# A change to a kernel

A Trainium2 kernel in raw Bass. Each change is traced through the code before it is run; then its result is given, and at the end why.

## The inputs

From the reference program:

~~~python
D_MODEL = 2048
BATCH = 1
SEQ = 256
DEPTH = 1
DEC_BATCH = 8
DEC_SEQ = 8
PAST_LEN = 2048
PAGE_SIZE = 128
D_MIX = 2 * D_MODEL
D_SSM = D_MIX // 2
D_CONV = D_MIX - D_SSM
SSD_HEAD_DIM = 64
SSD_HEADS = D_SSM // SSD_HEAD_DIM
SSD_GROUPS = 4
SSD_REP = SSD_HEADS // SSD_GROUPS
SSD_STATE = 128
SSD_CONV_W = 4
SSD_CHUNK = 128
D_XBC = D_SSM + 2 * SSD_GROUPS * SSD_STATE
CONF_CONV_W = 31
D_FF = 4 * D_MODEL
Z_END = D_SSM
XBC_END = Z_END + D_XBC
DT_END = XBC_END + SSD_HEADS
N_IN = DT_END + 2 * D_CONV
EPS = 1e-6
kernel_name = "hymba_ssd_conformer_sandwich_decoder_step"
_drawn_inputs = setup_inputs
def setup_inputs(seed: int = 0) -> dict:
    key = jax.random.key(seed)
    ks = jax.random.split(key, 24)
    nrm = lambda k, s, sc: jax.random.normal(k, s, jnp.float32) * sc
    dt0 = jnp.exp(jax.random.uniform(ks[8], (DEPTH, SSD_HEADS), jnp.float32) * (math.log(0.1) - math.log(0.001)) + math.log(0.001))
    dt_bias = dt0 + jnp.log(-jnp.expm1(-dt0))
    a_log = jnp.log(jax.random.uniform(ks[9], (DEPTH, SSD_HEADS), jnp.float32, 1.0, 16.0))
    return {
        "x_prompt": nrm(ks[0], (BATCH, SEQ, D_MODEL), 1.0),
        "x_sample": nrm(ks[1], (DEC_BATCH, DEC_SEQ, D_MODEL), 1.0),
        "state_ssm": nrm(ks[2], (DEPTH, DEC_BATCH, SSD_HEADS, SSD_HEAD_DIM, SSD_STATE), 0.3),
        "state_ssd_conv": nrm(ks[3], (DEPTH, DEC_BATCH, SSD_CONV_W - 1, D_XBC), 1.0),
        "state_conformer_conv": nrm(ks[4], (DEPTH, DEC_BATCH, CONF_CONV_W - 1, D_CONV), 0.5),
        "w_in": nrm(ks[5], (DEPTH, D_MODEL, N_IN), D_MODEL ** -0.5),
        "ssd_conv_w": nrm(ks[6], (DEPTH, SSD_CONV_W, D_XBC), SSD_CONV_W ** -0.5),
        "ssd_conv_b": nrm(ks[7], (DEPTH, D_XBC), 0.02),
        "dt_bias": dt_bias,
        "a_log": a_log,
        "d_skip": 1.0 + nrm(ks[10], (DEPTH, SSD_HEADS), 0.1),
        "ssd_norm_w": 1.0 + nrm(ks[11], (DEPTH, D_SSM), 0.05),
        "conf_conv_w": nrm(ks[12], (DEPTH, CONF_CONV_W, D_CONV), CONF_CONV_W ** -0.5),
        "conf_conv_b": nrm(ks[13], (DEPTH, D_CONV), 0.02),
        "conf_norm_w": 1.0 + nrm(ks[14], (DEPTH, D_CONV), 0.05),
        "conf_norm_b": nrm(ks[15], (DEPTH, D_CONV), 0.02),
        "w_out": nrm(ks[16], (DEPTH, D_MIX, D_MODEL), D_MIX ** -0.5),
        "norm_pre_mix": 1.0 + nrm(ks[17], (DEPTH, D_MODEL), 0.05),
        "norm_post_mix": 1.0 + nrm(ks[18], (DEPTH, D_MODEL), 0.05),
        "norm_pre_mlp": 1.0 + nrm(ks[19], (DEPTH, D_MODEL), 0.05),
        "norm_post_mlp": 1.0 + nrm(ks[20], (DEPTH, D_MODEL), 0.05),
        "w_up": nrm(ks[21], (DEPTH, D_MODEL, D_FF), D_MODEL ** -0.5),
        "w_down": nrm(ks[22], (DEPTH, D_FF, D_MODEL), D_FF ** -0.5),
    }
def setup_inputs(seed=0):
    import zlib
    import numpy as np
    out = dict(_drawn_inputs(seed))
    spreads = {}
    factors = {'conf_conv_b': 3.335, 'conf_norm_b': 6.93}
    for name, (base, spread) in spreads.items():
        noise = np.random.default_rng([zlib.crc32(name.encode()), seed]).standard_normal(out[name].shape)
        drawn = base * np.exp(spread * noise) if base else spread * noise
        out[name] = __import__('jax').numpy.asarray(drawn.astype(out[name].dtype))
    for name, factor in factors.items():
        out[name] = (out[name] * factor).astype(out[name].dtype)
    return out
~~~

## The kernel

This version passes the check below. Parts that the changes do not touch are left out, as marked.

~~~python
from contextlib import ExitStack
import numpy as np
import concourse.bass as bass
from concourse import mybir
F32 = mybir.dt.float32
F32R = mybir.dt.float32r
BF16 = mybir.dt.bfloat16
ALU = mybir.AluOpType
ACT = mybir.ActivationFunctionType
ds = bass.ds
P = 128
D = 2048
NT = D // P
SEQ = 256
NB, DS = 8, 8
TOK = SEQ + NB * DS
HEADS, HD, GROUPS, STATE = 32, 64, 4, 128
D_XBC = D + 2 * GROUPS * STATE
NX = D_XBC // P
# ... lines 20 to 24 left out
PEXT = HALO + SEQ
SEXT = HALO + DS
VLEN = PEXT + NB * SEXT
XPEXT = XHALO + SEQ
XSEXT = XHALO + DS
XLEN = XPEXT + NB * XSEXT
VNEW = HALO + NB * DS
# ... lines 32 to 59 left out
def build(nc, x_prompt, x_sample, state_ssm, state_ssd_conv, state_conf, w_in, ssd_conv_w, ssd_conv_b,
# ... lines 61 to 63 left out
    with ExitStack() as ctx:
# ... lines 65 to 87 left out
        xb = place("xb", [P, NX, TOK], at=ar + NT * VLEN)
# ... lines 89 to 109 left out
        h0t = place("h0t", [P, NB, P], at=sc + 2816)
# ... lines 111 to 163 left out
        hts = place("hts", [P, P], at=sm + 3904)
        ysum = place("ysum", [P, TOK], at=sm + 4032)
        gss = place("gss", [P, GROUPS, TOK], at=sm + 4352)
# ... lines 167 to 180 left out
        ps = ctx.enter_context(nc.psum_tensor("ps", [P, 8, 512], F32))
# ... lines 182 to 222 left out
        h0_trans, h0t_ready, pstart_done, hts_ready = (
            sem("h0_trans"), sem("h0t_ready"), sem("pstart_done"), sem("hts_ready"))
# ... lines 225 to 264 left out
        def _(sp):
            sp.dma_start(xn[0:NB * DS, 2, :], x_sample.rearrange("b s d -> (b s) d")).then_inc(x_in[2], 16)
# ... lines 267 to 344 left out
        def _(pool):
# ... lines 346 to 365 left out
            third = seqs(mtri[:, SEQ:TOK])
            v = st.inc(pool.affine_select(out=third, in_=third, compare_op=ALU.is_ge, fill=0.0, base=64,
                                          pattern=[[DS, NB], [1, DS]], channel_multiplier=-1))
            pool.wait_ge(pool_step, v)
            pool.affine_select(out=third, in_=third, compare_op=ALU.is_ge, fill=0.0, base=-64,
                               pattern=[[-DS, NB], [0, DS]], channel_multiplier=1)
# ... lines 372 to 376 left out
            v = st.inc(pool.affine_select(out=blk[:], in_=blk[:], compare_op=ALU.is_ge, fill=0.0, base=-64,
                                          pattern=[[-DS, NB]], channel_multiplier=1))
            pool.wait_ge(pool_step, v)
            pool.affine_select(out=blk[:], in_=blk[:], compare_op=ALU.is_ge, fill=0.0, base=64 + DS - 1,
                               pattern=[[DS, NB]], channel_multiplier=-1).then_inc(consts, 1)
# ... lines 382 to 394 left out
            def gather_v(i):
# ... lines 396 to 399 left out
                pool.tensor_copy(vst[:, :, 0:HALO], v_prompt(2 * i, 2, SEQ, PEXT))
# ... lines 401 to 403 left out
            def store_v(i):
                pool.wait_ge(vtok_ready, i + 1)
                pool.dma_start(p_cc[0, 0, :, ds(256 * i, 256)], vtok[0:HALO, :]).then_inc(vout, 16)
                pool.dma_start(s_cc[0, :, HALO - DS:HALO, ds(256 * i, 256)], vtok[HALO:VNEW, :]
                               ).then_inc(vout, 16)
            def sum_tile(j):
# ... lines 410 to 412 left out
                pool.tensor_tensor(msum[:, 0:SEQ], msum[:, 0:SEQ], vx[:, j, 0:SEQ], ALU.add)
                st.inc(pool.tensor_tensor(seqs(msum[:, SEQ:TOK]), seqs(msum[:, SEQ:TOK]),
                                          v_sample1(j, 0, DS), ALU.add))
# ... lines 416 to 441 left out
            pool.dma_start(s_cc[0, :, 0:HALO - DS, :], state_conf[0, :, DS:HALO, :]).then_inc(old_rows, 16)
# ... lines 443 to 552 left out
        def _(act):
# ... lines 554 to 557 left out
            def split(pair, kq, width=256):
# ... lines 559 to 561 left out
                act.activation(whi[:, kq, :, 0:width], raw[:, kq, :, 0:width], ACT.Copy).then_inc(hi_done, 1)
# ... lines 563 to 567 left out
            for r, c in enumerate((2, 0, 1)):
                n = P if c < 2 else NB * DS
# ... lines 570 to 577 left out
                if r == 0:
                    act.wait_ge(pmx_trans, 1)
                    act.activation(pmx[:], ps[:, 4, 480:480 + NT], ACT.Copy).then_inc(pmx_done, 1)
# ... lines 581 to 585 left out
            def first_halves(h):
                if h == 0:
                    act.wait_ge(raw_ready[0], 16)
                act.activation(whi[:, 0, 2 * h:2 * h + 2, :], raw[:, 0, 2 * h:2 * h + 2, :], ACT.Copy
                               ).then_inc(first_hi if h == 0 else hi_done, 1)
            def x_hi(t):
                act.activation(ahi[:, t, :], ps[:, 4 + t % 4, 0:TOK], ACT.Copy, scale=pmx[:, t:t + 1]
                               ).then_inc(ahi_done, 1)
            def x_keep(t):
                act.activation(xt0[:, t, :], ps[:, 4 + t % 4, 0:TOK], ACT.Copy).then_inc(x_copied, 1)
# ... lines 596 to 615 left out
            def conv_states(batch):
                act.wait_ge(xt_stored, 16)
                act.wait_ge(dt_mm, 1)
                for t in range(2 * batch, 2 * batch + 2):
                    act.wait_ge(cst_trans, t + 1)
                    act.activation(v_sample1(t, 0, HALO), ps[:, 7 - 3 * (t % 2), 0:NB * HALO].rearrange(
                        "p (b j) -> p b j", b=NB), ACT.Copy).then_inc(cst_done, 1)
            def xconv_states(h):
                act.wait_ge(sst_trans, h + 1)
                act.activation(xs[:, 12 * h:12 * h + 12, :], ps[:, 5, 0:288].rearrange("p (t r) -> p t r", t=12),
                               ACT.Copy).then_inc(sst_done, 1)
            def dt_part(c):
# ... lines 628 to 640 left out
                if c == 7:
                    act.wait_ge(dt_trans, 1)
                    act.activation(tcol[:], ps[:, 4, 0:288].rearrange("p (c r) -> p c r", c=3), ACT.Copy
# ... lines 644 to 649 left out
            def v_rows(i):
# ... lines 651 to 653 left out
                act.activation(vtok[:], ps[0:VNEW, 5, 0:256], ACT.Copy).then_inc(vtok_ready, 1)
            def conv_begin(j):
# ... lines 656 to 658 left out
                act.activation(vacc()[:, 0:SEQ], vx[:, j, k:k + SEQ], ACT.Identity, scale=w, bias=b)
                act.activation(seqs(vacc()[:, SEQ:TOK]), v_sample1(j, k, k + DS), ACT.Identity, scale=w,
# ... lines 661 to 686 left out
            act.activation(par[:, :, R_CONV:R_CONV + TAPS].rearrange("p t r -> p r t"),
                           ps[:, 5, 0:TAPS * NT].rearrange("p (r t) -> p r t", t=NT), ACT.Copy)
            act.activation(par[:, :, R_VEC:NROW].rearrange("p t r -> p r t"),
                           ps[:, 6, 0:P].rearrange("p (r t) -> p r t", t=NT), ACT.Copy)
            act.activation(sw[:].rearrange("p t r -> p r t"),
                           ps[:, 6, P:P + (XTAPS + 1) * NX].rearrange("p (r t) -> p r t", t=NX), ACT.Copy
                           ).then_inc(par_done, 1)
            act.wait_ge(dt_mm, 1)
            act.activation(dsum[:], ps[:, 4, 0:TOK], ACT.Copy).then_inc(dt_copied, 1)
# ... lines 696 to 699 left out
            def xbc_evac(i, p):
# ... lines 701 to 706 left out
                act.activation(buf[:, :, :, 0:XHALO],
                               xs[:, ds(4 * i + 2 * p, 2), :].rearrange("p n (b j) -> p n b j", b=NB), ACT.Copy)
                act.activation(xe[:, p, :, XHALO:XPEXT], ps[:, 2 * p:2 * p + 2, 0:SEQ], ACT.Copy)
                act.activation(buf[:, :, :, XHALO:XSEXT],
                               ps[:, 2 * p:2 * p + 2, SEQ:TOK].rearrange("p n (b j) -> p n b j", b=NB),
                               ACT.Copy).then_inc(read_act, 1)
# ... lines 713 to 718 left out
            def xbc_silu(i, p):
                act.wait_ge(xconv_done, 2 * i + p + 1)
                for n in range(2):
                    t = 4 * i + 2 * p + n
                    act.activation(xb[:, t, 0:SEQ], xacc(n)[:, 0:SEQ], ACT.Silu)
                    last = act.activation(seqs(xb[:, t, SEQ:TOK]), seqs(xacc(n)[:, XPEXT:XLEN])[:, :, 0:DS],
                                          ACT.Silu)
                last.then_inc(xb_done, 1)
            def x_rows(i):
# ... lines 728 to 730 left out
                act.activation(xtok[:], ps[0:XNEW, 5, :], ACT.Copy).then_inc(xtok_ready, 1)
# ... lines 732 to 769 left out
            def square_group(gg):
                act.wait_ge(cent_done, gg + 1)
                if gg == 3:
                    act.wait_ge(sq_added, 1)
                buf = sqb[gg if gg < 3 else 1]
                act.activation(buf[:, :, 0:SEQ], v_prompt(4 * gg, 4, 0, SEQ), ACT.Square)
                for n in range(4):
                    last = act.activation(seqs(buf[:, n, SEQ:TOK]), v_sample1(4 * gg + n, 0, DS), ACT.Square)
                last.then_inc(sq_ready, 1)
            z(0)
            with act.Fori(1, 3) as i:
                z(i)
            def conf_silu(gg):
                act.wait_ge(cn_done, gg + 1)
                for t in range(4 * gg, 4 * gg + 4):
                    w, b = par[:, t, R_NW:R_NW + 1], par[:, t, R_NB:R_NB + 1]
                    tile = cf[:, t, :]
                    last = act.activation(tile, tile, ACT.Silu, bias=b, scale=w)
                last.then_inc(silu_done, 1)
            act.wait_ge(vout, 2 * 16 * 8)
            act.wait_ge(xout, 2 * 16 * 6)
            for c in range(8):
                ahead(Q_Z, 3, c)
                if c == 2:
                    square_group(0)
                    square_group(1)
                if c == 3:
                    square_group(2)
                    square_group(3)
                    expect_root()
                if c == 5:
                    act.wait_ge(sq_used, 1)
                    root(rb[:], ps[:, 5, 0:TOK])
                if c == 6:
                    z_silu(3, 0)
            conf_silu(0)
            conf_silu(1)
            z_silu(3, 1)
            conf_silu(2)
            def b_rows(transposed):
                act.activation(bts[64:P, :], transposed, ACT.Copy)
                act.activation(bthi[64:P, :], transposed, ACT.Copy).then_inc(bts_ready, 1)
            def b_masked(i):
                act.wait_ge(bts_ready, i)
                for b in range(NB):
                    last = act.activation(bq[i % 2][64:P, b, :], bts[64:P, :], ACT.Copy, scale=blk[64:P, b:b + 1])
                last.then_inc(bq_ready, 1)
            def b_low(i):
                act.wait_ge(btlo_done, i)
                for b in range(NB):
                    own = slice(64 + 32 * (b // 4), 96 + 32 * (b // 4))
                    last = act.activation(bq[i % 2][32:64, b, :], btlo[own, :], ACT.Copy, scale=blk[own, b:b + 1])
                last.then_inc(bq_ready, 1)
            def b_high(i):
                act.wait_ge(bq_ready, 3 * i - 2)
                for h in range(2):
                    own = slice(64 + 32 * h, 96 + 32 * h)
                    last = act.activation(bq[i % 2][0:32, 4 * h:4 * h + 4, :],
                                          bq[i % 2][own, 4 * h:4 * h + 4, :].bitcast(F32), ACT.Copy)
                last.then_inc(bq_ready, 1)
            def load_h0(T, slot):
                act.dma_start(h0[:, slot], state_ssm[0].rearrange("b (t e) p n -> (e p) t b n", e=2)[:, T]
                              ).then_inc(h0_in[slot], 16)
            def store_h(T):
                act.wait_ge(hnew_done, T + 1)
                act.dma_start(s_ssm[0].rearrange("b (t e) p n -> (e p) t b n", e=2)[:, T], hout[:]
                              ).then_inc(hout_out, 16)
# ... lines 837 to 849 stand in the diff
                act.wait_ge(gn_mm, g + 1)
                act.activation(gss[:, g, :], ps[:, 5, 0:TOK], ACT.Copy).then_inc(gn_kept, 1)
            def gate_root(g):
                act.wait_ge(gn_kept, g + 1)
                act.activation(gss[:, g, :], gss[:, g, :], ACT.Sqrt, bias=eps[:, 0:1], scale=float(GROUPS)
                               ).then_inc(rooted, 1)
            def gate_hi(g):
                act.wait_ge(gn_done, g + 1)
                for t in range(4 * g, 4 * g + 4):
                    act.activation(ghi[:, t, :], zg[:, t, :], ACT.Copy, scale=par[:, t, R_SSD:R_SSD + 1]
                                   ).then_inc(ghi_done, 1)
            def wc(i, final=False):
                for j in range(4):
                    T = 4 * i + j
                    first = isinstance(i, int) and i == 0 and j == 0
                    ahead(Q_WC, i, 2 * j)
                    if not first:
                        ahead(Q_WC, i, 2 * j + 1)
                    if j == 0:
                        act.wait_ge(bt_trans, i + 1)
                        act.activation(btok[:], ps[:, 4, 0:384].rearrange("p (c n) -> p c n", c=3), ACT.Copy
                                       ).then_inc(btok_ready, 1)
                    if first:
# ... lines 873 to 879 stand in the diff
                        for h in range(2):
                            act.activation(xq[h][64:P, :], xdd[64:P, 2, :], ACT.Copy).then_inc(xhi_done, 1)
                    act.wait_ge(h0_trans, T + 1)
                    act.activation(h0t[:, 0:4, :], ps[:, 6, :].rearrange("p (b n) -> p b n", b=4), ACT.Copy)
                    act.activation(h0t[:, 4:8, :], ps[:, 7, :].rearrange("p (b n) -> p b n", b=4), ACT.Copy
                                   ).then_inc(h0t_ready, 1)
                    if i:
                        act.wait_ge(xhi_done, 2 * T - 6)
                        for h in range(2):
                            last = act.activation(xq[h][32:64, :], xdd[64 + 32 * h:96 + 32 * h, 2, :], ACT.Copy)
                        last.then_inc(xq_ready, 1)
                    if not first:
                        act.wait_ge(hnew_done, T)
                    if not (final and j == 3):
                        load_h0(T + 1, (j + 1) % 2)
                    if j == 0 and i >= 2:
                        gate_hi(i - 2)
                    if j == 1 and i >= 1:
# ... lines 898 to 910 stand in the diff
                    if j % 2:
                        p = j // 2
                        act.wait_ge(weights_used, 4 * (Q_WC + 2 * i + p) + 4)
                        act.activation(mix[:, ds(4 * i + 2 * p, 2), :], gemm_bank(0), ACT.Copy
                                       ).then_inc(read_act, 1)
                    if j == 1 and i >= 1:
                        gate_root(i - 1)
                    if j == 2 and i < 3:
                        b_masked(i + 1)
                    if j == 3 and i < 3:
                        b_low(i + 1)
                        b_high(i + 1)
                    store_h(T)
            act.wait_ge(dt_ready, 1)
            act.wait_ge(xb_done, 12)
            act.wait_ge(msum_done, 1)
            load_h0(0, 0)
            act.wait_ge(cn_done, 4)
            for i in range(3):
                wc(i)
            wc(3, final=True)
            ahead(Q_WS, 0, 0)
            gate_hi(2)
            for c in range(1, 4):
                ahead(Q_WS, 0, c)
            gate_keep(3)
            gate_root(3)
            ahead(Q_WS, 0, 4)
            gate_hi(3)
            for c in range(5, 8):
                ahead(Q_WS, 0, c)
            with act.Fori(1, 4) as i:
                for c in range(8):
                    ahead(Q_WS, i, c)
            expect_root()
            ahead(Q_MLP, 0, 0)
            for n in range(2):
                act.wait_ge(mix_last, n + 1)
                act.activation(sqm[:, n, :], mix[:, NT - 2 + n, :], ACT.Square).then_inc(sqm_done, 1)
            act.wait_ge(rms_mm, 1)
            root(q1[:], ps[:, 4, 0:TOK])
            ahead(Q_MLP, 0, 1)
            def square_x1(g):
                act.activation(sqx[:, 4 * g:4 * g + 4, :], mix[:, 4 * g:4 * g + 4, :], ACT.Square
                               ).then_inc(sqx_done, 1)
            for t in range(NT):
                act.wait_ge(xp_done, t + 1)
                act.activation(ahi[:, t, :], mix[:, t, :], ACT.Copy, scale=par[:, t, R_PREMLP:R_PREMLP + 1]
                               ).then_inc(ahi_done, 1)
                if t % 4 == 3:
                    square_x1(t // 4)
                if t in (5, 6, 9, 10):
                    ahead(Q_MLP, 0, {5: 2, 6: 3, 9: 4, 10: 5}[t])
            act.wait_ge(hout_out, 16 * NT)
            act.wait_ge(pst_out, 16 * NT)
            def hidden(q, i, p):
                n = 8 * q + 2 * i + p
                act.wait_ge(rh_done, n + 1)
                act.activation(hs[:], rh[:], ACT.Square).then_inc(hs_done, 1)
                act.wait_ge(hs_done, n + 1)
                act.activation(hhi[:, ds(4 * i + 2 * p, 2), :], hs[:], ACT.Copy).then_inc(hhi_done, 1)
            def up(q, i, c0=0):
                for c in range(c0, 8):
                    ahead(q_up(q), i, c)
                    if c % 4 == 3:
                        hidden(q, i, c // 4)
            def scaled(t):
                act.activation(yw[t // 12][:, t % 12, :], ya[:, t, :], ACT.Copy,
                               scale=par[:, t, R_POSTMLP:R_POSTMLP + 1]).then_inc(yw_done, 1)
            def keep_rows(g):
                act.wait_ge(x1_trans, g + 1)
                act.activation(yo[:, 0:2, 512 * g:512 * g + 512], ps[:, 4:6, :], ACT.Copy)
                rows, col = slice(64 * (g % 2), 64 * (g % 2) + 64), 1024 * (g // 2)
                act.activation(yo[rows, 2, col:col + 512], ps[0:64, 6, :], ACT.Copy).then_inc(x1_rows, 1)
# ... lines 985 to 997 left out
            def down(q, i, last=False):
                for c in range(8):
                    if not (last and c >= 6):
                        ahead(q_down(q), i, c)
                    if c % 4 == 3 and isinstance(q, int) and q == 0:
                        p = c // 4
                        act.wait_ge(weights_used, 4 * (q_down(q) + 2 * i + p) + 4)
                        act.activation(ya[:, ds(4 * i + 2 * p, 2), :], gemm_bank(p), ACT.Copy
# ... lines 1006 to 1037 left out
            for k, (g, c) in enumerate(OUT_BLOCKS):
                if c == 1:
                    act.wait_ge(out_done, k + 1)
                    act.dma_start(y_prompt[0, P:SEQ, 512 * g:512 * g + 512], yo[:, 1, 512 * g:512 * g + 512]
# ... lines 1042 to 1050 left out
        def _(dve):
# ... lines 1052 to 1061 left out
            dve.memset(xn[NB * DS:P, 2, :], 0.0).then_inc(xs_done, 1)
# ... lines 1063 to 1066 left out
            for r, c in enumerate((2, 0, 1)):
                n = P if c < 2 else NB * DS
# ... lines 1069 to 1117 left out
            def dt_part(c):
                if c == 0:
# ... lines 1120 to 1127 left out
                    chain(dve.memset(seqs(hw[:, CUM, SEQ:TOK])[:, :, 0:1], 0.0))
# ... lines 1129 to 1139 left out
                if c == 3:
# ... lines 1141 to 1152 left out
                    dve.tensor_tensor(seqs(hw[:, DL, SEQ:TOK]),
                                      seqs(hw[:, E, SEQ:TOK])[:, :, DS - 1:DS].to_broadcast([HEADS, NB, DS]),
                                      seqs(hw[:, E, SEQ:TOK]), ALU.subtract).then_inc(dt_dve, 1)
# ... lines 1156 to 1174 left out
            def make_v(i):
                dve.wait_ge(weights_used, 8 if isinstance(i, int) and i == 0 else 4 * (Q_GLU + 2 * i + 1) + 4)
                dve.wait_ge(read_act, i + 1)
                dve.tensor_tensor(v_prompt(2 * i, 2, HALO, PEXT), ps[:, 2:4, 0:SEQ], sg[:, :, 0:SEQ], ALU.mult)
                for n in range(2):
                    last = dve.tensor_tensor(v_sample1(2 * i + n, HALO, SEXT), seqs(ps[:, 2 + n, SEQ:TOK]),
                                             seqs(sg[:, n, SEQ:TOK]), ALU.mult)
# ... lines 1182 to 1185 left out
            def conv(j, c):
# ... lines 1187 to 1190 left out
                acc = (vacc()[:, 0:SEQ], seqs(vacc()[:, SEQ:TOK]))
                for k in range(CUTS[c] - 1, CUTS[c + 1] - 1, -1):
                    src = (vx[:, j, k:k + SEQ], v_sample1(j, k, k + DS))
# ... lines 1194 to 1266 left out
            row_p = row[:, 0:SEQ].unsqueeze(1).to_broadcast([P, 4, SEQ])
            row_s = seqs(row[:, SEQ:TOK]).unsqueeze(1).to_broadcast([P, 4, NB, DS])
            def center(gg):
                v = v_prompt(4 * gg, 4, 0, SEQ)
                dve.tensor_tensor(v, v, row_p, ALU.subtract)
                v = v_sample(4 * gg, 4, 0, DS)
                dve.tensor_tensor(v, v, row_s, ALU.subtract).then_inc(cent_done, 1)
            def normalize(gg):
                dve.wait_ge(weights_used, 4 * (Q_WC - 1) + gg + 1)
                out = cf[:, 4 * gg:4 * gg + 4, :]
                dve.tensor_tensor(out[:, :, 0:SEQ], v_prompt(4 * gg, 4, 0, SEQ), row_p, ALU.mult)
                dve.tensor_tensor(out[:, :, SEQ:TOK].rearrange("p n (b j) -> p n b j", b=NB),
                                  v_sample(4 * gg, 4, 0, DS), row_s, ALU.mult).then_inc(cn_done, 1)
# ... lines 1280 to 1301 left out
            dve.wait_ge(rooted, 2)
            dve.reciprocal(row, rb[:]).then_inc(var_root, 1)
            dve.wait_ge(var_root, 1)
            normalize(0)
            normalize(1)
            ahead(Q_Z, 3, 7)
            conf_act(0)
            normalize(2)
            normalize(3)
            conf_act(1)
            xt3 = ps[:, 4, 0:384].rearrange("p (c h d) -> p c h d", c=3, h=2)
            def gate_scale(g):
                dve.wait_ge(rooted, 3 + g)
                dve.reciprocal(gss[:, g, :], gss[:, g, :]).then_inc(gn_root, 1)
            def gate_mult(g):
                dve.wait_ge(gn_root, g + 1)
                dve.tensor_tensor(zg[:, 4 * g:4 * g + 4, :], zg[:, 4 * g:4 * g + 4, :],
                                  gss[:, g, :].unsqueeze(1).to_broadcast([P, 4, TOK]), ALU.mult
                                  ).then_inc(gn_done, 1)
            def gate_lo(g):
                for t in range(4 * g, 4 * g + 4):
                    dve.wait_ge(ghi_done, t + 1)
                    dve.scalar_tensor_tensor(out=glo[:, t, :], in0=zg[:, t, :], scalar=par[:, t, R_SSD:R_SSD + 1],
                                             in1=ghi[:, t, :].bitcast(F32), op0=ALU.mult, op1=ALU.subtract
                                             ).then_inc(gact_ready, 1)
            def b_lowest(i):
                dve.wait_ge(bts_ready, i)
                dve.tensor_tensor(btlo[64:P, :], bts[64:P, :], bthi[64:P, :].bitcast(F32), ALU.subtract
                                  ).then_inc(btlo_done, 1)
            def wc(i):
                for j in range(4):
                    T = 4 * i + j
                    first = isinstance(i, int) and i == 0 and j == 0
                    if not first:
                        ahead(Q_WC, i, 2 * j)
                    dve.wait_ge(xtile_trans, T + 1)
                    if not first:
                        dve.wait_ge(y_done, T)
                    dve.tensor_tensor(xd[:].rearrange("p c (h d) -> p c h d", h=2), xt3,
                                      tcol[:, :, ds(HEADS + 2 * T, 2)].unsqueeze(3).to_broadcast([P, 3, 2, HD]),
                                      ALU.mult)
                    dve.tensor_tensor(xdd[:].rearrange("p c (h d) -> p c h d", h=2), xt3,
                                      tcol[:, :, ds(2 * HEADS + 2 * T, 2)].unsqueeze(3).to_broadcast([P, 3, 2, HD]),
                                      ALU.mult).then_inc(xd_ready, 1)
                    cb = ps[:, 2, 0:TOK]
                    if j == 0:
                        dve.wait_ge(cb_done, i + 1)
                        dve.tensor_tensor(cb, cb, mtri[:], ALU.mult).then_inc(cb_masked, 1)
                        dve.wait_ge(cb_masked, i + 1)
                    if first:
                        conf_act(2)
                    dve.wait_ge(exp_done, 2 * T + 1)
                    dve.tensor_tensor(wgt[:, 0, :], cb, wgt[:, 0, :], ALU.mult).then_inc(mixw_done, 1)
                    if i:
                        dve.wait_ge(xhi_done, 2 * T - 6)
                        for h in range(2):
                            own = slice(64 + 32 * h, 96 + 32 * h)
                            last = dve.tensor_tensor(xq[h][0:32, :], xdd[own, 2, :], xq[h][own, :].bitcast(F32),
                                                     ALU.subtract)
                        last.then_inc(xq_ready, 1)
                    if j == 2 and i < 3:
                        b_lowest(i + 1)
                    if first:
                        dve.wait_ge(btok_ready, i + 1)
                        dve.tensor_tensor(bm[:], btok[:, 2, :].unsqueeze(1).to_broadcast([P, NB, P]),
                                          blk[:].unsqueeze(2).to_broadcast([P, NB, P]), ALU.mult
# ... lines 1368 to 1373 stand in the diff
                    dve.wait_ge(exp_done, 2 * T + 2)
                    dve.tensor_tensor(wgt[:, 1, :], cb, wgt[:, 1, :], ALU.mult).then_inc(mixw_done, 1)
# ... lines 1376 to 1383 stand in the diff
                        dve.wait_ge(hout_out, 16 * T)
                        dve.wait_ge(pst_out, 16 * T)
                    v = st.inc(dve.tensor_scalar(s0s[:], ps[:, 4, 0:P], ecb[:, P - 1:P], None, ALU.mult))
                    dve.wait_ge(dve_step, v)
                    dve.tensor_tensor(pst[:], ps[:, 4, P:2 * P], s0s[:], ALU.add).then_inc(pst_done, 1)
                    for b in range(NB):
                        col = P + DS * b + DS - 1
                        last = dve.scalar_tensor_tensor(
                            out=hout[:, b, :], in0=h0[:, j % 2, b, :], scalar=ecb[:, col:col + 1],
                            in1=ps[:, 6 + b // 4, (b % 4) * P:(b % 4 + 1) * P], op0=ALU.mult, op1=ALU.add)
                    last.then_inc(hnew_done, 1)
                    dve.wait_ge(y_done, T + 1)
                    v1 = st.inc(dve.tensor_tensor(yoff[:], ps[:, 5, TOK:512], ecb[:], ALU.mult))
                    v2 = st.inc(dve.scalar_tensor_tensor(
                        out=ysum[:], in0=xb[:, T, :], scalar=par[:, T, R_DSKIP:R_DSKIP + 1],
                        in1=ps[:, 5, 0:TOK], op0=ALU.mult, op1=ALU.add))
                    dve.wait_ge(dve_step, v2)
                    dve.tensor_tensor(ysum[:, P:TOK], ysum[:, P:TOK], yoff[:], ALU.add).then_inc(y_read, 1)
                    dve.wait_ge(y_read, T + 1)
                    dve.tensor_tensor(zg[:, T, :], ysum[:], zg[:, T, :], ALU.mult).then_inc(g_done, 1)
                    dve.wait_ge(g_done, T + 1)
            dve.wait_ge(dt_ready, 1)
            dve.wait_ge(read_act, 28)
            for i in range(4):
                wc(i)
            def first_ws():
                ahead(Q_WS, 0, 0)
                gate_lo(2)
                for c in range(1, 4):
                    ahead(Q_WS, 0, c)
                gate_scale(3)
                gate_mult(3)
                ahead(Q_WS, 0, 4)
                gate_lo(3)
                for c in range(5, 8):
                    ahead(Q_WS, 0, c)
                dve.wait_ge(hout_out, 16 * NT)
                for c in range(3):
                    last = dve.tensor_scalar(diag[:, c, :], ident[:], sx[:, c:c + 1], None, ALU.mult)
                last.then_inc(sdiag_done, 1)
                for p in range(2):
                    dve.wait_ge(weights_used, 4 * Q_WS + 7 + p)
                    m = mix[:, 2 * p:2 * p + 2, :]
                    dve.tensor_tensor(m, gemm_bank(p), m, ALU.add).then_inc(read_dve, 1)
            def scale_x(g):
                x = xr[:, 4 * g:4 * g + 4, :]
                dve.tensor_tensor(x, x, ps[:, 5, 0:TOK].unsqueeze(1).to_broadcast([P, 4, TOK]), ALU.mult
                                  ).then_inc(q1s_done, 1)
            def ws(i, last=False, scale_from=None):
                for c in range(8):
                    ahead(Q_WS, i, c)
                    if scale_from is not None and c in (1, 5):
                        scale_x(scale_from + c // 4)
                    if c % 4 == 3:
                        p = c // 4
                        if not (last and p):
                            dve.wait_ge(weights_used, 4 * (Q_WS + 2 * i + p) + 4)
                        if last and p:
                            for n in range(2):
                                dve.wait_ge(*((mix_tile, 1) if n == 0 else (weights_used, 4 * (Q_WS + 7) + 4)))
                                m = mix[:, NT - 2 + n, :]
                                ins = dve.tensor_tensor(m, ps[:, 2 + n, 0:TOK], m, ALU.add)
                                ins.then_inc(mix_last, 1)
                            dve.sem_inc(read_dve, 1)
                        else:
# ... lines 1449 to 1586 left out
        def _(pe):
# ... lines 1588 to 1667 left out
            for k in range(NT):
                own = slice(HEADS * (k % 4), HEADS * (k % 4) + HEADS)
# ... lines 1670 to 1781 left out
            def scan_front(i, j):
                T = 4 * i + j
                first = isinstance(i, int) and i == 0 and j == 0
                if j == 0:
                    if not first:
                        pe.wait_ge(pst_done, T)
                        pe.wait_ge(hts_ready, T)
# ... lines 1789 to 1792 left out
                    for c, off in enumerate((0, P, TOK - P)):
                        last = pe.transpose(ps[:, 4, c * P:(c + 1) * P], xb[:, NT + i, off:off + P], ident[:])
                    last.then_inc(bt_trans, 1)
                    for c, off in enumerate((0, P, TOK - P)):
                        hi = min((c + 1) * P, TOK)
                        last = pe.matmul(ps[:, 2, c * P:hi], xb[:, NT + i, off:off + P], xb[:, NT + GROUPS + i, c * P:hi],
                                         start=True, stop=True)
                    last.then_inc(cb_done, 1)
                    pe.wait_ge(btok_ready, i + 1)
                else:
                    pe.wait_ge(pst_done, T)
                for c, off in enumerate((0, P, TOK - P)):
                    last = pe.transpose(ps[:, 4, c * P:(c + 1) * P], xb[:, T, off:off + P], ident[:])
                last.then_inc(xtile_trans, 1)
                if j == 2 and i < 3:
                    pe.wait_ge(bts_ready, i + 1)
                segment(T, 0, first)
                pe.wait_ge(h0_in[j % 2], 16 * (2 * i + j // 2 + 1))
                if not first:
                    pe.wait_ge(hnew_done, T)
                for b in range(NB):
                    last = pe.transpose(ps[:, 6 + b // 4, (b % 4) * P:(b % 4 + 1) * P], h0[:, j % 2, b, :],
                                        ident[:])
                last.then_inc(h0_trans, 1)
                if j == 1 and i:
                    gate_mean(i - 1)
            def gate_mean(g):
                pe.wait_ge(gss_done, g + 1)
                pe.wait_ge(y_read, 4 * g + 5 if g < 3 else NT)
                pe.matmul(ps[:, 5, 0:TOK], mean1[:], gss[:, g, :], start=True, stop=True).then_inc(gn_mm, 1)
            def segment(T, e, first):
                if not (first and e == 0):
                    pe.wait_ge(exp_done, 2 * T + e)
                pe.matmul(ps[:, 3, 0:TOK], sel[:, ds(2 * T + e, 1)].to_broadcast([P, P]), cum3[:],
                          start=True, stop=True).then_inc(seg_done, 1)
            def within():
                for c in range(3):
                    lo, hi = c * P, min((c + 1) * P, TOK)
                    for e in range(2):
                        last = pe.matmul(ps[e * HD:(e + 1) * HD, 5, lo:hi], xd[:, c, e * HD:(e + 1) * HD],
                                         wgt[:, e, lo:hi], start=True, stop=True)
                return last
            def scan_back(i, j):
                T = 4 * i + j
                first = isinstance(i, int) and i == 0 and j == 0
                if j == 1 and i < 3:
                    pe.wait_ge(exp_done, 2 * T + 1)
                    pe.transpose(ps[:, 3, TOK:448], xb[:, NT + i + 1, TOK - P:TOK], ident[:]).then_inc(bts_trans, 1)
                segment(T, 1, first)
                if not first:
                    pe.wait_ge(ecb_ready, T)
                pe.wait_ge(selt_ready, T + 1)
                pe.wait_ge(mixw_done, 2 * T + 1)
                pe.matmul(ps[:, 2, TOK:512], selt[:].rearrange("p h d -> p (h d)"),
                          ecum3[:, P:TOK], start=True, stop=True).then_inc(ecb_mm, 1)
                pe.wait_ge(xd_ready, T + 1)
                pe.wait_ge(btok_ready, i + 1)
                pe.matmul(ps[:, 4, 384:512], btok[:, 0, :], xdd[:, 0, :], start=True, stop=True
                          ).then_inc(pstart_done, 1)
                if not first:
                    pe.wait_ge(y_read, T)
                if j == 1 and i:
                    pe.wait_ge(gn_kept, i)
                pe.wait_ge(h0t_ready, T + 1)
                if i == 0:
                    pe.wait_ge(bm_ready, 1)
                    for h in range(2):
                        own_rows = slice(64 + 32 * h, 96 + 32 * h)
                        pe.matmul(ps[:, 6 + h, :], xdd[own_rows, 2, :], bm[own_rows, 4 * h:4 * h + 4, :],
                                  start=True, stop=True)
                else:
                    pe.wait_ge(xq_ready, 2 * T - 6)
# ... lines 1865 to 1880 stand in the diff
                first = isinstance(i, int) and i == 0
                for j in range(4):
                    p, kq = j // 2, 2 * (j % 2)
                    if first and j < 2:
                        pe.wait_ge(act_ready, NT + 4 * kq + 4)
                    if kq == 0:
                        pe.wait_ge(read_act, 28 + 2 * i + p if not first or p else 27)
                    granule(Q_WC + 2 * i + p, kq, 0, ahi, alo)
                    scan_front(i, j)
                    if first and j < 2:
                        pe.wait_ge(act_ready, NT + 4 * kq + 8)
                    granule(Q_WC + 2 * i + p, kq + 1, 0, ahi, alo)
                    scan_back(i, j)
            for i in range(4):
                wc(i)
            def piece(s, slot, kq, bank, hi, lo, first=False):
                pe.wait_ge(lo_done[slot], s // 4 + 1)
                for n in range(2):
                    out = ps[:, bank + n, 0:TOK]
                    for k in range(4):
                        kk = 4 * kq + k
                        if first and n == 0:
                            pe.wait_ge(act_ready, 2 * NT + kk + 1)
                        wh, wl = whi[:, slot, k, n * P:(n + 1) * P], wlo[:, slot, k, n * P:(n + 1) * P]
                        pe.matmul(out, wh, hi[:, kk, :], start=(kk == 0), stop=False)
                        pe.matmul(out, wh, lo[:, kk, :], start=False, stop=False)
                        last = pe.matmul(out, wl, hi[:, kk, :], start=False, stop=(kk == NT - 1))
                last.then_inc(weights_used, 1)
            def gemm(pair0, i, hi, lo, counts, operand=None):
                for p in range(2):
                    for s, v in counts(p):
                        pe.wait_ge(s, v)
                    for kq in range(4):
                        if operand and p == 0:
                            pe.wait_ge(operand[0], operand[1] + operand[2] * (kq + 1))
                        granule(pair0 + 2 * i + p, kq, 2 * p, hi, lo)
            for s in range(8):
                p, kq = WS_FIRST[s]
                if s == 0:
                    pe.wait_ge(read_act, 36)
                if s == 2:
                    pe.wait_ge(mixw_done, 2 * NT)
                    pe.wait_ge(ecb_ready, NT)
                if s == 3:
                    gate_mean(3)
                pe.wait_ge(gact_ready, 4 * kq + 4)
                piece(4 * Q_WS + s, s % 4, kq, 2 * p, ghi, glo)
            pe.wait_ge(sdiag_done, 1)
            pe.wait_ge(rooted, 6)
            for c in range(3):
                last = pe.matmul(ps[:, 5, c * P:min((c + 1) * P, TOK)], ones[:], diag[:, c, 0:min(P, TOK - c * P)],
                                 start=True, stop=True)
            last.then_inc(s_mm, 1)
            with pe.Fori(1, 3) as i:
                gemm(Q_WS, i, ghi, glo, lambda p: [(read_dve, 8 + 2 * i + p - 1)])
            for p in range(2):
                pe.wait_ge(read_dve, 8 + 6 + p - 1)
                for kq in range(4):
                    granule(Q_WS + 6 + p, kq, 2 * p, ghi, glo, by_tile=mix_tile if p and kq == 3 else None)
            pe.wait_ge(acc_done, 1)
            pe.matmul(ps[:, 4, 0:TOK], mean1[:], acc2[:, 0, :], start=True, stop=False)
            for n in range(2):
                pe.wait_ge(sqm_done, n + 1)
                last = pe.matmul(ps[:, 4, 0:TOK], mean1[:], sqm[:, n, :], start=False, stop=(n == 1))
            last.then_inc(rms_mm, 1)
# ... lines 1946 to 1986 left out
            def quarter(q, last_read):
# ... lines 1988 to 1994 left out
            def turn_x1(g):
# ... lines 1996 to 1998 left out
                for n in range(4):
                    t, cols = 4 * g + n, slice(n * P, (n + 1) * P)
                    pe.transpose(ps[:, 4, cols], mix[:, t, 0:P], ident[:])
                    pe.transpose(ps[:, 5, cols], mix[:, t, P:SEQ], ident[:])
                    last = pe.transpose(ps[0:64, 6, cols], mix[:, t, SEQ:TOK], ident[:])
                last.then_inc(x1_trans, 1)
            quarter(1, lambda p: [(read_act, 43 + p)])
            quarter(2, lambda p: [(read_dve, 15 + p)])
            quarter(3, lambda p: [(read_dve, 23 + p)])
# ... lines 2008 to 2026 left out
            def mean_rows(squares, first, stop):
# ... lines 2028 to 2030 left out
                for h in range(2):
                    last = pe.matmul(ps[64 * h:64 * h + 64, COL_BANKS[2], 0:1], squares[:, SEQ:TOK], mean1[:, 0:1],
                                     start=first, stop=stop)
                return last
            def turn_out(k):
# ... lines 2036 to 2038 left out
                for h in range(2 if c == 2 else 1):
                    for n in range(4):
                        t = 4 * (g + h) + n
                        rows, lo = (slice(0, P), c * P) if c < 2 else (slice(64 * h, 64 * h + 64), SEQ)
# ... lines 2043 to 2068 left out
_OUTS = [(1, SEQ, D), (NB, DS, D), (1, 1, HEADS, HD, STATE), (1, 1, XHALO, D_XBC), (1, 1, HALO, D),
# ... lines 2070 to 2085 left out
~~~

## The check

Each version is built for the chip and then run in the instruction-level simulator with its race detector on. The run must end, and the outputs must be finite and agree with the reference within bounds. A version can fail by a data race, a semaphore race, a deadlock, NaN or inf, wrong values, a read of memory that it has not written, or a refusal by the build. The simulator fills memory that was never written with NaN and refuses most reads of bytes that still belong to an earlier tile. The race detector takes semaphore waits and drains, with what follows from them, as order. Queue order serves between TensorE's matmuls and transposes, except in the row-tile case below; on another engine it does not order a compute instruction's write after an earlier compute instruction's read, whatever the distance. It also counts as data races, when nothing orders them, two engines on one PSUM bank and 32-partition quadrant, reads included; two matmuls from different row tiles of one tiling mode into one bank and quadrant; and two Pool instructions in which different Q7 cores both read or both write the same 16 partitions, the cores being counted from each operand's start partition. A wait on an engine's compute instruction covers its earlier compute instructions. Most reads of SBUF or PSUM bytes last written under another tensor's name are refused, padding included.

## Change 1, to the kernel above

~~~diff
--- before.py
+++ after.py
@@ -837,13 +837,14 @@
                 act.wait_ge(pst_done, T + 1)
                 act.dma_start(p_ssm[0, 0].rearrange("(t e) p n -> (e p) t n", e=2)[:, T], pst[:]
                               ).then_inc(pst_out, 16)
-            def decay(T, e):
+            def distances(T, e):
                 act.wait_ge(seg_done, 2 * T + e + 1)
                 for c in range(3):
                     lo, hi = c * P, min((c + 1) * P, TOK)
                     last = act.activation(wgt[:, e, lo:hi], ps[:, 3, lo:hi], ACT.Relu, scale=-1.0,
                                           bias=tcol[:, c, ds(2 * T + e, 1)])
                 last.then_inc(span_done, 1)
+            def decays(T, e):
                 act.wait_ge(span_done, 2 * T + e + 1)
                 act.activation(wgt[:, e, :], wgt[:, e, :], ACT.Exp, scale=-1.0).then_inc(exp_done, 1)
             def gate_keep(g):
@@ -873,7 +874,8 @@
                         conf_silu(3)
                     else:
                         act.wait_ge(y_done, T)
-                    decay(T, 0)
+                    distances(T, 0)
+                    decays(T, 0)
                     if i:
                         act.wait_ge(xd_ready, T + 1)
                         act.wait_ge(st_done, T)
@@ -898,13 +900,14 @@
                         gate_keep(i - 1)
                     if first:
                         ahead(Q_WC, i, 2 * j + 1)
+                    distances(T, 1)
+                    act.wait_ge(pstart_done, T + 1)
+                    act.activation(hts[:], ps[:, 4, 384:512], ACT.Copy).then_inc(hts_ready, 1)
                     act.wait_ge(ecb_mm, T + 1)
                     if not first:
                         act.wait_ge(y_read, T)
                     act.activation(ecb[:], ps[:, 2, TOK:512], ACT.Copy).then_inc(ecb_ready, 1)
-                    act.wait_ge(pstart_done, T + 1)
-                    act.activation(hts[:], ps[:, 4, 384:512], ACT.Copy).then_inc(hts_ready, 1)
-                    decay(T, 1)
+                    decays(T, 1)
                     if j == 1 and i < 3:
                         act.wait_ge(bts_trans, i + 1)
                         b_rows(ps[64:P, 3, TOK:448])
@@ -1368,6 +1371,8 @@
                                           ).then_inc(bm_ready, 1)
                     if j == 1 and i >= 2:
                         gate_lo(i - 2)
+                    if j == 2 and i >= 1:
+                        gate_scale(i - 1)
                     if j == 3 and i >= 1:
                         gate_mult(i - 1)
                     ahead(Q_WC, i, 0 if first else 2 * j + 1)
@@ -1376,8 +1381,6 @@
                     if first:
                         conf_act(3)
                         ahead(Q_WC, i, 1)
-                    if j == 2 and i >= 1:
-                        gate_scale(i - 1)
                     dve.wait_ge(st_done, T + 1)
                     dve.wait_ge(ecb_ready, T + 1)
                     if not first:
@@ -1865,16 +1868,16 @@
                     pe.wait_ge(bq_ready, 3 * i)
                     for h in range(2):
                         pe.matmul(ps[:, 6 + h, :], xq[h][:], bq[i % 2][:, 4 * h:4 * h + 4, :], start=True, stop=True)
+                for b in range(NB):
+                    for e in range(4):
+                        quarter = slice(e * P // 4, (e + 1) * P // 4)
+                        pe.matmul(ps[quarter, 5, 448 + DS * b:456 + DS * b], h0t[:, b, quarter],
+                                  xb[:, NT + GROUPS + i, SEQ + DS * b:SEQ + DS * (b + 1)], start=True, stop=True)
                 pe.wait_ge(hts_ready, T + 1)
                 pe.matmul(ps[:, 5, TOK:448], hts[:], xb[:, NT + GROUPS + i, P:SEQ], start=True, stop=True)
                 for c in range(2):
                     last = pe.matmul(ps[:, 4, c * P:(c + 1) * P], xdd[:, c, :], btok[:, c, :], start=True, stop=True)
                 last.then_inc(st_done, 1)
-                for b in range(NB):
-                    for e in range(4):
-                        quarter = slice(e * P // 4, (e + 1) * P // 4)
-                        pe.matmul(ps[quarter, 5, 448 + DS * b:456 + DS * b], h0t[:, b, quarter],
-                                  xb[:, NT + GROUPS + i, SEQ + DS * b:SEQ + DS * (b + 1)], start=True, stop=True)
                 pe.wait_ge(mixw_done, 2 * T + 2)
                 within().then_inc(y_done, 1)
             def wc(i):
~~~

### Trace

1. The hunks, in order.
- Act: `decay` becomes `distances` (bank 3 to `wgt[:, e]`, `span_done`) and `decays` (Exp, `exp_done`).
- Act: the e=0 call becomes both halves, back to back.
- Act: `distances(T, 1)` and the `hts` copy (bank 4, 384:512) now stand before the `ecb` copy (bank 2, 320:512), with `decays(T, 1)` after.
- DVE: `gate_scale(i - 1)` moves ahead of the second `ahead` and the second `wgt` product.
- PE: the 32 small matmuls into bank 5, 448:512, move ahead of the `hts_ready` wait, the `hts` matmul and the `st_done` matmuls.

2. Counts of `span_done`. At T=0, `distances(0,0)` gives 1 at its last piece, `decays(0,0)` waits 1; `distances(0,1)` gives 2, `decays(0,1)` waits 2. At T=7 the values are 15 and 16; at T=15, 31 and 32. Each wait matches one source.

3. Does the early write of `wgt[:,1,:]` hit a reader? The old readers are Act's own Exp, the DVE product and `within()` of T-1. Act has passed `act.wait_ge(y_done, T)` before `distances(T, 0)`, and `y_done` sits on the last matmul of `within()`, which waited `mixw_done` 2T. At T=0 there is no earlier scan reader.

4. Bank 3. `distances(T,1)` waits `seg_done` 2T+2. Up to T=14 the next PE write there is `segment(T+1,0)`, behind `exp_done` 2T+2, which `decays(T,1)` gives after the reads; after T=15 it is the `piece` at s=2, behind `mixw_done` 2*NT. The j=1 transpose into columns 320:448 precedes `segment(T,1)` on PE; its Act read is followed by `bts_ready`, awaited at j=2. A start flag clears bits, not data, by the Trainium skill's PSUM page.

5. Does waiting for `pstart_done` before `ecb_ready` make a cycle? PE reaches that matmul through `ecb_ready` T, `selt_ready` T+1, `mixw_done` 2T+1, `xd_ready` T+1 and `btok_ready`. None needs `ecb_ready` T+1. At T=0 DVE gives `xd_ready` and the first product after `exp_done` 1, before its `exp_done` 2 wait. The old `exp_done` 2T+2 already needed `ecb_mm`, `pstart_done` and `seg_done`, so the set is unchanged. The `selt` code is left out; its printed wait on PE keeps its place.

6. Bank 2: Act copies `ecb` while DVE may read `cb`. The e=0 product finishes before `mixw_done` 2T+1, which PE awaits before `ecb_mm`. The e=1 product waits `exp_done` 2T+2, issued after the `ecb` copy. Both sides closed.

7. `hts_ready` no longer covers the `ecb` copy. At j=0 PE waits `pst_done` T and `hts_ready` T, then writes `cb` in bank 2. With T=4, `pst_done` 4 follows DVE's `ecb_ready` 4 wait, so the copy is still ordered before the matmul. The overwriting of `ecb` remains behind `y_read` T.

8. Bank 4 and `hts`. After the pstart matmul PE touches banks 6, 7 and 5, and reaches bank 4 only after `hts_ready` T+1. DVE's `xt3` reads ended by `xd_ready`, awaited before pstart; its later reads follow `st_done`. The `hts` buffer's previous reader is covered by `y_done` T.

9. The moved PE loop. Its bank 5 columns were read by DVE for T-1; `y_read` T is awaited above. At T=5, `gate_keep(0)` reads bank 5 on Act, and `gn_kept` 1 is awaited above too. At T=0, `h0t_ready` 1 covers Act's earlier bank 5 reads, and `xd_ready` 1 and `bm_ready` 1 cover DVE's. `h0t` is complete at `h0t_ready` T+1; its next overwrite follows `y_done` T+1.

10. Row tiles: for i=0 the 32-row matmuls go to banks 6 and 7, the moved loop uses all 128 rows into bank 5. No bank is shared. The loop's data survive the later `hts` matmul at 320:448, since every group is one matmul with start and its columns are disjoint.

11. `gate_scale` at T=6 waits `rooted` 3, given by `gate_root(0)` at Act's T=5. DVE has already awaited `exp_done` 13, later on the Act queue, so it cannot block. The reciprocal is in place on `gss[:,0,:]`; `gate_mult(0)` at T=7 waits `gn_root` 1. For i=3, `rooted` 5 behaves likewise. No wait was dropped from between.

12. The riskiest new access is the bank 5 loop ahead of `hts_ready`; `y_read`, `gn_kept` and `h0t_ready` above it close it. The weakened cover of `hts_ready` is carried by `pst_done`. No fault stands, so a pass is forecast.

Verdict before the run: it passes the check (chance of passing: 93 in 100).

### Result

The version passed the check. It also gave the right result on a Trainium2 chip.

## Why change 1 passed

A near version failed with a data race:

~~~text
PsumBankConflict: PSUM bank conflict (core 0): PE WRITE(ps) and the earlier Activation READ(ps) both use PSUM bank 4, partitions 0-31, and nothing orders them: the earlier instruction is Activation instruction #440 and engine PE is only synchronized with Activation instructions through #434.
Prior Instruction I-2447 : ACT Activation wait:S[pstart_done]>=1 out=[dt.float32@hts_133_set:[[128, 128], [1, 128]]] in=[dt.float32@ps_set+2432:[[4096, 128], [1, 128]], 0, 1, 0] func=ActivationFunctionType.Copy  update:S[hts_ready]++1
[cut]
~~~

From that version to this one:

~~~diff
--- before.py
+++ after.py
@@ -904,9 +904,9 @@
                     act.wait_ge(pstart_done, T + 1)
                     act.activation(hts[:], ps[:, 4, 384:512], ACT.Copy).then_inc(hts_ready, 1)
-                    decays(T, 1)
                     act.wait_ge(ecb_mm, T + 1)
                     if not first:
                         act.wait_ge(y_read, T)
                     act.activation(ecb[:], ps[:, 2, TOK:512], ACT.Copy).then_inc(ecb_ready, 1)
+                    decays(T, 1)
                     if j == 1 and i < 3:
                         act.wait_ge(bts_trans, i + 1)
@@ -1869,9 +1869,4 @@
                     for h in range(2):
                         pe.matmul(ps[:, 6 + h, :], xq[h][:], bq[i % 2][:, 4 * h:4 * h + 4, :], start=True, stop=True)
-                for c in range(2):
-                    last = pe.matmul(ps[:, 4, c * P:(c + 1) * P], xdd[:, c, :], btok[:, c, :], start=True, stop=True)
-                last.then_inc(st_done, 1)
-                pe.wait_ge(hts_ready, T + 1)
-                pe.matmul(ps[:, 5, TOK:448], hts[:], xb[:, NT + GROUPS + i, P:SEQ], start=True, stop=True)
                 for b in range(NB):
                     for e in range(4):
@@ -1879,4 +1874,9 @@
                         pe.matmul(ps[quarter, 5, 448 + DS * b:456 + DS * b], h0t[:, b, quarter],
                                   xb[:, NT + GROUPS + i, SEQ + DS * b:SEQ + DS * (b + 1)], start=True, stop=True)
+                pe.wait_ge(hts_ready, T + 1)
+                pe.matmul(ps[:, 5, TOK:448], hts[:], xb[:, NT + GROUPS + i, P:SEQ], start=True, stop=True)
+                for c in range(2):
+                    last = pe.matmul(ps[:, 4, c * P:(c + 1) * P], xdd[:, c, :], btok[:, c, :], start=True, stop=True)
+                last.then_inc(st_done, 1)
                 pe.wait_ge(mixw_done, 2 * T + 2)
                 within().then_inc(y_done, 1)
~~~

The place that could most easily break is PSUM bank 4. Activation copies columns 384:512 into `hts`, while PE next writes columns 0:256 with the two `st_done` matmuls. Different columns give no protection: the checker counts one bank and 32-partition quadrant, and the Trainium skill's PSUM page says disjoint columns of a bank still collide.

What keeps it right is `pe.wait_ge(hts_ready, T + 1)`, ahead of both the `hts` matmul and the bank 4 matmuls. Between the `pstart_done` matmul and that wait, PE writes only banks 6, 7 and 5, so moving the 32 small bank 5 matmuls forward leaves bank 4 alone.

The near version issued `ps[:, 4, c * P:(c + 1) * P]` before that wait. Its message names the Activation read waiting on `pstart_done` at 1 and updating `hts_ready`: the `hts` copy at T=0. The PE write is not printed; it is likely the first `st_done` matmul. PE was synchronized only through Activation #434, likely by `h0t_ready`, and the copy is #440. In the passing version the wait precedes those matmuls, as it did before the change. The other difference, the place of `decays(T, 1)`, does not order that pair.

The trace in hindsight. The forecast was right. Step 8 decided it: PE "reaches bank 4 only after `hts_ready` T+1", the very order the near version lacked. The recounts hold: `span_done` 31 and 32 at T=15, `pst_done` 4 behind `ecb_ready` 4, `exp_done` 13 at T=6, `rooted` 3 and 5, and `gn_kept` 1 at T=5. Step 12 ranks the bank 5 loop as riskiest; the message points to bank 4, which step 8 had closed. Step 5 rests partly on the left-out `selt` code. Step 3 names only scan readers of `wgt`; its placement is left out, so sharing with other buffers was not tested there. The run settles both doubts for the simulator, and the chip gave the right result.

To carry over. When matmuls are reordered around a semaphore wait, check which PSUM bank each one writes and whether another engine's read of that bank, at any columns of the same quadrant, is covered by a wait that still stands before the write.
